# A change to a kernel

A Trainium2 kernel in raw Bass. Each change is traced through the code before it is run; then its result is given, and at the end why.

## The inputs

From the reference program:

~~~python
D_MODEL = 2048
BATCH = 1
SEQ = 512
DEPTH = 1
N_MIXERS = 2
NSA_HEADS = 16
NSA_GROUPS = 4
NSA_HEAD_DIM = 128
NSA_REP = NSA_HEADS // NSA_GROUPS
CMP_LEN = 32
CMP_STRIDE = 16
SEL_BLOCK = 64
N_SELECT = 16
WINDOW = 512
Q_BLOCK = 128
NSA_IN = NSA_HEADS * NSA_HEAD_DIM + 6 * NSA_GROUPS * NSA_HEAD_DIM + 3 * NSA_HEADS
ML_HEADS = 8
ML_V_DIM = D_MODEL // ML_HEADS
ML_QK_DIM = ML_V_DIM // 2
ML_CHUNK = 64
ML_IN = 2 * ML_HEADS * ML_QK_DIM + 2 * ML_HEADS * ML_V_DIM + 2 * ML_HEADS
D_FF = -(-8 * D_MODEL // (3 * 256)) * 256
EPS = 1e-6
NEG_INIT = -1e30
kernel_name = 'hybrid_nsa_mlstm_swiglu_trunk'
_drawn_inputs = setup_inputs
def setup_inputs(seed: int = 0) -> dict:
    key = jax.random.key(seed)
    ks = jax.random.split(key, 24)
    n_nsa = sum(1 for i in range(DEPTH) if i % N_MIXERS == 0)
    n_ml = sum(1 for i in range(DEPTH) if i % N_MIXERS == 1)
    dh = NSA_HEAD_DIM
    f32 = jnp.float32
    def nrm(k, shape, scale):
        return jax.random.normal(k, shape, f32) * scale
    f_bias = jnp.linspace(3.0, 6.0, ML_HEADS, dtype=f32)
    b_if = jnp.concatenate([nrm(ks[14], (n_ml, ML_HEADS), 0.1),
                            f_bias[None, :] + nrm(ks[15], (n_ml, ML_HEADS), 0.1)], axis=-1)
    return {
        'x': nrm(ks[0], (BATCH, SEQ, D_MODEL), 1.0),
        'norm_mix_g': 1.0 + nrm(ks[1], (DEPTH, D_MODEL), 0.02),
        'norm_ffn_g': 1.0 + nrm(ks[2], (DEPTH, D_MODEL), 0.02),
        'nsa_w_in': nrm(ks[3], (n_nsa, D_MODEL, NSA_IN), D_MODEL ** -0.5),
        'nsa_b_gate': nrm(ks[4], (n_nsa, 3 * NSA_HEADS), 0.1),
        'nsa_q_norm_g': 1.0 + nrm(ks[5], (n_nsa, dh), 0.02),
        'nsa_k_norm_g': 1.0 + nrm(ks[6], (n_nsa, 3, dh), 0.02),
        'nsa_cmp_pos': nrm(ks[7], (n_nsa, 2, CMP_LEN, dh), 0.1),
        'nsa_cmp_w1': nrm(ks[8], (n_nsa, 2, CMP_LEN * dh, dh), (CMP_LEN * dh) ** -0.5),
        'nsa_cmp_b1': nrm(ks[9], (n_nsa, 2, dh), 0.02),
        'nsa_cmp_w2': nrm(ks[10], (n_nsa, 2, dh, dh), dh ** -0.5),
        'nsa_w_out': nrm(ks[11], (n_nsa, NSA_HEADS * dh, D_MODEL), (NSA_HEADS * dh) ** -0.5),
        'ml_w_in': nrm(ks[12], (n_ml, D_MODEL, ML_IN), D_MODEL ** -0.5),
        'ml_b_if': b_if,
        'ml_out_norm_g': 1.0 + nrm(ks[13], (n_ml, ML_HEADS * ML_V_DIM), 0.02),
        'ml_w_out': nrm(ks[16], (n_ml, ML_HEADS * ML_V_DIM, D_MODEL), (ML_HEADS * ML_V_DIM) ** -0.5),
        'ffn_w_gate': nrm(ks[17], (DEPTH, D_MODEL, D_FF), D_MODEL ** -0.5),
        'ffn_w_up': nrm(ks[18], (DEPTH, D_MODEL, D_FF), D_MODEL ** -0.5),
        'ffn_w_down': nrm(ks[19], (DEPTH, D_FF, D_MODEL), D_FF ** -0.5),
    }
def setup_inputs(seed=0):
    import zlib
    import numpy as np
    out = dict(_drawn_inputs(seed))
    spreads = {}
    factors = {'norm_mix_g': 8.0,
     'norm_ffn_g': 3.832,
     'nsa_b_gate': 7.011,
     'nsa_q_norm_g': 8.0,
     'nsa_k_norm_g': 8.0,
     'nsa_cmp_b1': 8.0}
    for name, (base, spread) in spreads.items():
        noise = np.random.default_rng([zlib.crc32(name.encode()), seed]).standard_normal(out[name].shape)
        drawn = base * np.exp(spread * noise) if base else spread * noise
        out[name] = __import__('jax').numpy.asarray(drawn.astype(out[name].dtype))
    for name, factor in factors.items():
        out[name] = (out[name] * factor).astype(out[name].dtype)
    return out
~~~

## The kernel

This version passes the check below. Parts that the changes do not touch are left out, as marked.

~~~python
import concourse.bass as bass
from concourse import mybir
from contextlib import ExitStack
P = 128
S, D = 512, 2048
HEADS, GROUPS, DH = 16, 4, 128
REP = HEADS // GROUPS
CMP_LEN, CMP_STRIDE = 32, 16
N_CMP = (S - CMP_LEN) // CMP_STRIDE + 1
CPAD = 32
SEL_BLOCK, N_SELECT, WINDOW = 64, 16, 512
D_FF = 5632
EPS = 1e-6
MASKED = -2.0 ** 100
FLOOR = -2.0 ** 66
TT = S // P
# ... lines 17 to 23 left out
CMP_UNITS = 13
P0, P_UNITS = 2 * CMP_UNITS, 16
A0 = P0 + GROUPS * P_UNITS
# ... lines 27 to 40 left out
LAST_UNIT = (SLABS - 1, G_UNITS - 1)
LAST = GROUPS - 1
# ... lines 43 to 55 stand in the diff
assert sum(FILL_A, HEAD_FILL) + TAIL_A + [END_A] == list(range(48)) and len(FILL_A) == STEPS
def nsa_swiglu_block(nc, x, mix_g, ffn_g, w_in, b_gate, q_g, k_g, cmp_pos, cmp_w1, cmp_b1, cmp_w2,
# ... lines 58 to 60 left out
    NC4 = N_CMP * GROUPS
    ctx = ExitStack()
    with ctx:
        def sb(name, shape, dt=f32):
            return ctx.enter_context(nc.sbuf_tensor(name, shape, dt))
        def over(name, shape, at, dt=f32):
            return nc.alloc_sbuf_tensor_at(name, shape, dt, offset=at)
        def sem(name):
            return ctx.enter_context(nc.semaphore(name))
# ... lines 70 to 74 left out
        x2 = x_rows
        q_at = nc.sbuf_base
        qh, ql = sb("qh", [P, REP, S], f32r), sb("ql", [P, REP, S], f32r)
# ... lines 78 to 87 left out
        kst, vst = sb("kst", [P, 2, S]), sb("vst", [P, 2, S])
# ... lines 89 to 99 left out
        sq = sb("sq", [P, 2, S])
# ... lines 101 to 108 left out
        gains = sb("gains", [P, 3])
# ... lines 110 to 118 left out
        ptc = sb("ptc", [3 * CPAD, S], f32r)
        rqs, rqn, nrq = (sb(n, [P, REP * TT]) for n in ("rqs", "rqn", "nrq"))
# ... lines 121 to 124 left out
        ps = ctx.enter_context(nc.psum_tensor("ps", [P, 8, S], f32))
        def bank(b):
            return ps[:, b, :]
        rows_loaded, gain_loaded, gain2_loaded = sem("rows_loaded"), sem("gain_loaded"), sem("gain2_loaded")
        w2_loaded, bgate_loaded = sem("w2_loaded"), sem("bgate_loaded")
        x_loaded = [sem(f"x_loaded{t}") for t in range(TT)]
        x2_loaded = sem("x2_loaded")
        raw_loaded = [sem(f"raw_loaded{i}") for i in range(RAW)]
        hi_ready, lo_ready, units_used = sem("hi_ready"), sem("lo_ready"), sem("units_used")
        zeroed, consts_ready = sem("zeroed"), sem("consts_ready")
        vector_done = sem("vector_done")
        ones_ready, gain_banks, gain_ready = sem("ones_ready"), sem("gain_banks"), sem("gain_ready")
        ss_done, rms_den, rms_root, h_ready = sem("ss_done"), sem("rms_den"), sem("rms_root"), sem("h_ready")
        hT_banks, hT_hi, hT_lo = sem("hT_banks"), sem("hT_hi"), sem("hT_lo")
        rowsT_done, cols_ready, pos_hi, pos_lo = sem("rowsT_done"), sem("cols_ready"), sem("pos_hi"), sem("pos_lo")
        gateT_copied, gates_done = sem("gateT_copied"), sem("gates_done")
        gate_arg, gate_exp, gates_ready = sem("gate_arg"), sem("gate_exp"), sem("gates_ready")
        c_hi, c_lo, hb_ready, gelu_done = sem("c_hi"), sem("c_lo"), sem("hb_ready"), sem("gelu_done")
        kc_done, kc_sq, kc_raw, kcsum_done, kc_den = (sem(n) for n in ("kc_done", "kc_sq", "kc_raw", "kcsum_done", "kc_den"))
# ... lines 144 to 149 stand in the diff
        group_ready, cs_done, cs_ready, c_exp, pc_ready = (sem(n) for n in ("group_ready", "cs_done", "cs_ready", "c_exp", "pc_ready"))
        trc_done, ptc_hi, ptc_ready = sem("trc_done"), sem("ptc_hi"), sem("ptc_ready")
# ... lines 152 to 158 stand in the diff
        tile_done, m_tile = sem("tile_done"), sem("m_tile")
        down_loaded = [sem(f"down_loaded{i}") for i in range(4)]
        t3_loaded, t3_summed, t1_summed = sem("t3_loaded"), sem("t3_summed"), sem("t1_summed")
        sums_ready, m_sums = sem("sums_ready"), sem("m_sums")
        y_added, stored = sem("y_added"), sem("stored")
# ... lines 164 to 167 left out
        w1_v = cmp_w1[0].rearrange("t (j l p) c -> t j p l c", l=8, p=P)
        w_out_v = w_out[0].rearrange("(q k p) c -> q p k c", k=4, p=P)
# ... lines 170 to 175 stand in the diff
            def __init__(self, eng):
                self.eng, self.base, self.local, self.per, self.i = eng, 0, 0, 0, 0
# ... lines 178 to 180 left out
            def settle(self):
                wait(self.eng, vector_done, self.base + self.local, self.per, self.i)
# ... lines 183 to 190 left out
        def proj_bank(p, part):
            return 2 if isinstance(p, int) and p == 0 and part % 2 == 0 else 6
# ... lines 193 to 206 left out
        def _(sp):
# ... lines 208 to 255 left out
            def up_unit(n, s, i, j):
                b, q, w = j // 8, j % 8 // 2, (w_gate_v, w_up_v)[j % 2]
                src = w[q][:, :, bass.ds(i * 1024 + s * 512 + b * 256, 256)]
                for dst, half in k_halves(n, src, 4):
                    sp.dma_start(dst, half).then_inc(raw_loaded[n % RAW], 16)
            def down_block(r, s, i, quad):
# ... lines 262 to 264 left out
                for b in range(2):
                    src = w_down_v[c][:, bass.ds(i * 2 + s, 1), b, col:col + 512].rearrange("p s n -> p (s n)")
# ... lines 267 to 300 left out
        def _(pool):
# ... lines 302 to 319 left out
            pool.affine_select(out=causal_cmp[:, :, :], in_=causal_cmp[:, :, :], compare_op=ALU.is_ge,
                               fill=MASKED, base=-(CMP_LEN - 1), pattern=[[P, TT], [-CMP_STRIDE, CPAD]],
# ... lines 322 to 332 left out
            def group_roots(p):
                wait(pool, k_den, 1, 1, p)
                inverse_root(krr[:, :], k_root)
                for b in range(2):
                    wait(pool, q_den, b + 1, 2, p)
                    inverse_root(rqn[:, b * 2 * TT:(b + 1) * 2 * TT], rqn_ready)
            group_roots(0)
            with pool.Fori(0, LAST) as g:
                group_roots(g + 1)
            for t in range(TT):
# ... lines 343 to 348 stand in the diff
            for turn in range(2 * SLABS):
                pool.wait_ge(down_loaded[0], 32 * (turn + 1))
                pool.wait_ge(down_loaded[1], 32 * (turn + 1))
                pool.dma_start(down[:, 1, :], down[:, 0, :], accum_op=ALU.add).then_inc(t1_summed, 16)
                pool.wait_ge(down_loaded[3], 32 * (turn + 1))
                pool.wait_ge(t3_loaded, 32 * (turn + 1))
                pool.dma_start(t3[:, :], down[:, 3, :], accum_op=ALU.add).then_inc(t3_summed, 16)
        @block.scalar
        def _(act):
            def copy(dst, src):
                return nc.scalar.activation(dst, src, ACT.Copy)
            def square(dst, src):
                return nc.scalar.activation(dst, src, ACT.Square)
            def split(n, per=0, i=0):
                wait(act, raw_loaded[n % RAW], 32 * (n // RAW + 1), 32 * per // RAW, i)
                if n >= RING:
                    wait(act, units_used, n - RING + 1, per, i)
                copy(wh[:, n % RING, :], raw[:, n % RAW, :]).then_inc(hi_ready, 1)
# ... lines 367 to 389 left out
            for ty in range(2):
                for j in range(CMP_UNITS):
                    n = ty * CMP_UNITS + j
                    if j in (3, 7):
                        act.wait_ge(units_used, n + 1)
                        for grp in ((j - 3) // 2, (j - 3) // 2 + 1):
                            src = bank(grp).rearrange("p (c l) -> p l c", l=CMP_STRIDE)
                            copy(cbh[:, :, 1:-1, grp], src).then_inc(c_hi, 1)
                    if n == CMP_UNITS + 8:
                        act.wait_ge(units_used, n + 1)
                        copy(pbuf[:, 0, :], bank(5)).then_inc(gateT_copied, 1)
                    split(n + RING)
                    if n == CMP_UNITS:
                        act.wait_ge(kc_done, 1)
                        square(sq[:, 0, 0:NC4], bank(6)[:, 0:NC4]).then_inc(kc_sq, 1)
# ... lines 405 to 408 left out
                    if j == CMP_UNITS - 1:
                        act.wait_ge(hb_ready, ty + 1)
                        src = bank(4)[:, GROUPS:GROUPS + NC4]
                        if ty == 0:
                            dsts = [hdn[:, :, :].rearrange("p c g -> p (c g)")]
                        else:
                            src = src.rearrange("p (c g) -> p g c", g=GROUPS)
                            dsts = [hdn3[:, :, r, 0:N_CMP] for r in range(3)]
# ... lines 417 to 440 stand in the diff
            def values_split(p):
                wait(act, vst_ready, 2, 2, p)
# ... lines 443 to 456 stand in the diff
                    copy(vc[:, :, :].rearrange("p g d -> p (g d)"), bank(5)[0:3 * CPAD, :]).then_inc(vc_hi, 1)
                if u == 2:
# ... lines 459 to 463 left out
            def attention(g, fill, tail, last):
# ... lines 465 to 467 left out
                def probs(i):
                    nk = (i % TT + 1) * P
                    wait(act, nb_ready, i + 1, STEPS, g)
# ... lines 471 to 473 left out
                def pt_part(i):
                    wait(act, tr_done, i + 1, STEPS, g)
                    if i >= TT and i % TT == 0:
                        wait(act, pv_done, i // TT, 2 * REP, g)
# ... lines 478 to 480 left out
                def head_out(h):
                    wait(act, pv_done, 2 * (h + 1), 2 * REP, g)
                    if last:
                        copy(hTh[:, OWN + h, :], bank(1)).then_inc(own_hi, 1)
                    else:
                        copy(ot[:, bass.ds(g * REP + h, 1), :].rearrange("p a b -> p (a b)"), bank(1))\
                            .then_inc(o_ready, 1)
# ... lines 488 to 497 stand in the diff
                            split(P0 + P_UNITS + u + RING, P_UNITS, g)
                if last:
                    act.wait_ge(o_ready, OWN)
# ... lines 501 to 507 left out
                for i in range(1, STEPS + 1):
                    if i < STEPS:
                        probs(i)
                    if i == 1:
                        splits(ended(HEAD_FILL))
                    j = i - 1
                    if j % 8 == 0 and j < STEPS:
                        wait(act, trc_done, j // 8 + 1, REP, g)
                        copy(ptc[:, :], bank(0)[0:3 * CPAD, :]).then_inc(ptc_hi, 1)
# ... lines 517 to 535 stand in the diff
                    values_split(g + 1)
            for g in range(LAST):
                attention(g, FILL_P, TAIL_P, False)
            attention(LAST, FILL_A, TAIL_A, True)
            def hidden_part(c):
                for kk in range(4):
                    act.wait_ge(h2T_banks, 4 * c + kk + 1)
                    copy(hTh[:, 4 * c + kk, :], bank(kk + 4 * (c == 3))).then_inc(h2T_hi, 1)
            for c in range(4):
# ... lines 545 to 548 left out
                for t in range(TT):
                    act.wait_ge(x2b_added, 4 * c + 4)
                    if c or t:
                        act.wait_ge(x2_sq, 4 * c + t)
# ... lines 553 to 559 left out
            def down_split(n, s, i, j):
                turn, o = 2 * (s - 1) + j // QUAD, j % QUAD
                if o in (0, 1, 5):
                    r = (0, 2, 0, 0, 0, 3)[o]
                    wait(act, down_loaded[r], 32 * (turn + 1), 128, i)
                    src = down[:, r, :]
                elif o in (3, 4):
                    src, done = ((down[:, 1, :], t1_summed), (t3[:, :], t3_summed))[o - 3]
                    wait(act, done, 16 * (turn + 1), 64, i)
                else:
                    src, done = (down[:, 0, :], T2_DONE) if o == 2 else (down[:, 2, :], T4_DONE)
# ... lines 571 to 605 left out
        def _(dve):
            own = Own(dve)
            def lo(dst, src, hi, done):
                nc.vector.tensor_tensor(dst, src, hi.bitcast(f32), ALU.subtract).then_inc(done, 1)
# ... lines 610 to 643 left out
            for ty in range(2):
                for j in range(CMP_UNITS):
# ... lines 646 to 660 left out
                    if j in (3, 7):
                        for grp in ((j - 3) // 2, (j - 3) // 2 + 1):
                            dve.wait_ge(c_hi, 4 * ty + grp + 1)
                            src = bank(grp).rearrange("p (c l) -> p l c", l=CMP_STRIDE)
# ... lines 665 to 683 left out
                    if n == CMP_UNITS + 8:
                        dve.wait_ge(kc_hi, 1)
                        lo(kcl[:, :, 0:N_CMP], sq[:, 0, 0:NC4].rearrange("p (c g) -> p g c", g=GROUPS),
                           kch[:, :, 0:N_CMP], kc_lo)
                    if j == CMP_UNITS - 1:
                        dve.wait_ge(units_used, n + 1)
                        own.done(nc.vector.tensor_tensor(hb[:, ty:ty + 1], bank(4)[:, 0:1], cols[:, 64 + ty:65 + ty],
                                                         ALU.add))
# ... lines 692 to 702 stand in the diff
                    .then_inc(k_den, 1)
            def keys_diag(p):
                wait(dve, k_root, 1, 1, p)
                for j in range(8):
                    last = nc.vector.tensor_scalar(diag[:, j, :], ident[:, :], krr[:, j:j + 1], None, ALU.mult)
                last.then_inc(kdiag_ready, 1)
            def keys_norm(p, b):
# ... lines 710 to 723 stand in the diff
                lo(kl[:, :, :], kst[:, :, :], kh[:, :, :], k_lo)
            def values_split(p):
                wait(dve, v_hi, 1, 1, p)
# ... lines 727 to 734 stand in the diff
                    keys_diag(0)
# ... lines 736 to 747 stand in the diff
                    at = vc[CPAD:2 * CPAD, :, :].rearrange("p g d -> p (g d)")
                    lo(at, bank(5)[CPAD:2 * CPAD, :], at, vc_ready)
                if u == 2:
                    dve.wait_ge(gates_done, 1)
                    dve.wait_ge(bgate_loaded, 16)
                    nc.vector.tensor_tensor(gates[:, :, :], bank(4).rearrange("p (t c) -> p t c", t=TT)[:, :, P - NG:P],
                                            bgate[:, :].rearrange("p (a c) -> p a c", a=1).to_broadcast([P, TT, NG]),
                                            ALU.add).then_inc(gate_arg, 1)
# ... lines 756 to 765 left out
            def attention(g, fill, tail, last):
# ... lines 767 to 770 left out
                own.done(nc.vector.tensor_copy(gates_g[:, :, :], gates[:, :, bass.ds(g * (3 * REP), 3 * REP)]))
# ... lines 772 to 774 left out
                values_split(g)
                def first_out(q):
# ... lines 777 to 794 stand in the diff
                            split(P0 + P_UNITS + u + RING, P_UNITS, g)
                if last:
# ... lines 797 to 799 left out
                own.done(nc.vector.tensor_scalar(nrq[:, :], rqn[:, :], -1.0, None, ALU.mult))
                own.settle()
                wait(dve, s_done, 1, STEPS, g)
# ... lines 803 to 849 left out
                def weigh(i):
# ... lines 851 to 858 left out
                    if i == 0:
                        wait(dve, s_done, 2, STEPS, g)
                    nc.vector.tensor_scalar(pbuf[:, i % 2, 0:nk], pbuf[:, i % 2, 0:nk], wgt[:, e], gate, ALU.mult, ALU.mult)\
                        .then_inc(p_ready, 1)
                def pt_part(i):
                    wait(dve, pt_hi, i + 1, STEPS, g)
                    if i + 2 < STEPS:
                        wait(dve, s_done, i + 3, STEPS, g)
                    for (dst, src), (hi, _) in zip(pt_tiles(i, ptl), pt_tiles(i, pth)):
                        last_ = nc.vector.tensor_tensor(dst, src, hi.bitcast(f32), ALU.subtract)
# ... lines 869 to 872 left out
                    for q in range(2, OWN // 2):
                        first_out(q)
# ... lines 875 to 880 stand in the diff
                        maximum(i)
                    if i == 1:
                        compressed_weigh()
# ... lines 884 to 903 stand in the diff
                    if j == KSUM_AT - 1:
                        keys_den(g + 1)
# ... lines 906 to 914 left out
                        keys_split(g + 1)
                if last:
# ... lines 917 to 923 stand in the diff
            attention(LAST, FILL_A, TAIL_A, True)
            def hidden_part(c):
                for kk in range(4):
                    dve.wait_ge(h2T_hi, 4 * c + kk + 1)
                    lo(hTl[:, 4 * c + kk, :], bank(kk + 4 * (c == 3)), hTh[:, 4 * c + kk, :], h2T_lo)
            for c in range(4):
                for half in range(2):
                    u = 2 * c + half
                    dve.wait_ge(units_used, B0 + u + 1)
                    for b in range(2):
                        at = x2[:, 2 * b:2 * b + 2, u * 256:(u + 1) * 256]
                        nc.vector.tensor_tensor(at, at, bank(4 + 2 * half + b).rearrange("p (t c) -> p t c", t=2),
                                                ALU.add).then_inc(x2b_added, 1)
# ... lines 937 to 962 left out
            def add(out_, a, b):
                nc.vector.tensor_tensor(out_, a, b, ALU.add).then_inc(sums_ready, 1)
            def down_split(n, s, i, j):
# ... lines 966 to 972 left out
                src = (down[:, 0, :], down[:, 2, :], down[:, 0, :], down[:, 1, :], t3[:, :], down[:, 3, :], down[:, 2, :])[o]
# ... lines 974 to 1056 left out
        def _(pe):
            def mm(out_, a, b, start=False, stop=False):
                return nc.tensor.matmul(out_, a, b, start=start, stop=stop, skip_group_check=True)
# ... lines 1060 to 1063 left out
            def arrive(n, per=0, i=0):
                wait(pe, lo_ready, n + 1, per, i)
            def columns_half(n, q, half, bk):
                for kk in range(4):
                    k, at = 4 * q + kk, slice(kk * 256 + half * P, kk * 256 + half * P + P)
                    last = mm3(bank(bk), (wh[:, n % RING, at], wl[:, n % RING, at]), (hTh[:, k, :], hTl[:, k, :]),
# ... lines 1070 to 1075 stand in the diff
                    for kk in range(4):
                        k, at = 4 * q + kk, slice(kk * 256, (kk + 1) * 256)
                        ts = slice((2 * half + tt) * P, (2 * half + tt + 1) * P)
                        last = mm3(bank(bk)[:, tt * 256:(tt + 1) * 256], (hTh[:, k, ts], hTl[:, k, ts]),
                                   (wh[:, n % RING, at], wl[:, n % RING, at]),
# ... lines 1081 to 1086 stand in the diff
                    n = 4 * t + q
                    if n >= 8:
# ... lines 1089 to 1129 left out
            for ty in range(2):
                for j in range(CMP_UNITS):
# ... lines 1132 to 1168 left out
                    if n == CMP_UNITS + 6:
                        pe.wait_ge(kc_diag, 1)
                        mm(bank(7)[:, 0:NC4], inv128[0:NC4, :], sq[0:NC4, 0, 0:NC4], True, True).then_inc(kcb_done, 1)
            def proj_half(u, half, per, i, p):
# ... lines 1173 to 1175 left out
                if isinstance(p, int) and p == 0:
                    if u == 4:
                        wait(pe, vc_ready, 1)
                    if u == 8:
                        wait(pe, vst_ready, half + 1)
                    if u == 12:
                        wait(pe, kst_ready, half + 1)
                else:
                    if u == 4:
                        wait(pe, vst_ready, half + 1, 2, p)
                    if u == 8:
# ... lines 1187 to 1192 stand in the diff
                else:
                    columns_half(n, u % 4, half, bk)
            def keys_sums(p):
                wait(pe, ksq_ready, 2, 2, p)
                for j in range(8):
                    last = mm(bank(0)[:, j:j + 1], sq[:, j // TT, j % TT * P:(j % TT + 1) * P], inv128[:, 0:1], True, True)
                last.then_inc(ksum_done, 1)
            def keys_bcast(p, b):
# ... lines 1201 to 1203 left out
                for t in range(TT):
                    last = mm(bank(0)[:, t * P:(t + 1) * P], inv128[:, :], diag[:, b * TT + t, :], True, True)
# ... lines 1206 to 1216 stand in the diff
                if u == 1:
                    pe.wait_ge(gelu_done, 2)
                    pe.wait_ge(gateT_copied, 1)
                    for grp in range(GROUPS):
                        last = mm(bank(5)[0:3 * CPAD, grp * DH:(grp + 1) * DH],
# ... lines 1222 to 1237 left out
                    wait(pe, k_norm, 2)
                    queries_sums(0, 0)
# ... lines 1240 to 1247 stand in the diff
                        mm(bank(i // 8)[:, at:at + 2 * CPAD], qh[:, h, ts], kcg[:, :, :].rearrange("p n c -> p (n c)"),
                           start=True)
                        last = mm(bank(i // 8)[:, at:at + CPAD], ql[:, h, ts], kcg[:, 0, :], stop=True)
                    last.then_inc(cs_done, 1)
                def scores(i):
                    h, b, t = i // (2 * TT), i // TT % 2, i % TT
                    ts, nk, bk = slice(t * P, (t + 1) * P), (t + 1) * P, bank(2 + i % 2)
                    if i >= 2:
                        wait(pe, nb_ready, i - 1, STEPS, g)
                    mm3(bk[:, 0:nk], (qh[:, h, ts], ql[:, h, ts]), (kh[:, b, 0:nk], kl[:, b, 0:nk]), True, True)\
                        .then_inc(s_done, 1)
                def values(m):
                    h, b = m // 2, m % 2
                    if m == 0:
                        wait(pe, v_lo, 1, 1, g)
                    if b == 0:
                        wait(pe, ptc_ready, h + 1, REP, g)
                        if h and last_group:
                            pe.wait_ge(own_lo, h)
                        elif h:
                            wait(pe, o_ready, h, REP, g)
                        mm(bank(1), vcg[:, :], ptc[:, :], start=True)
                    wait(pe, pt_lo, TT * (m + 1), STEPS, g)
                    for k in range(TT):
                        vs, at = slice(b * DH, (b + 1) * DH), slice(PT_AT[k] + k, PT_AT[k] + TT)
# ... lines 1273 to 1275 left out
                    last.then_inc(pv_done, 1)
                def filler(w):
# ... lines 1278 to 1283 stand in the diff
                    c, q = u // 3, u % 3
                    if half == 0:
                        arrive(A0 + u)
# ... lines 1287 to 1293 stand in the diff
                scores(0)
                scores(1)
# ... lines 1296 to 1303 left out
                for i in range(STEPS):
# ... lines 1305 to 1309 left out
                    if i % 8 == 0:
                        h = i // 8
                        wait(pe, pc_ready, h + 1, REP, g)
                        if h:
                            wait(pe, ptc_ready, h, REP, g)
# ... lines 1315 to 1318 left out
                        for tt in range(TT):
                            last = nc.tensor.transpose(bank(0)[0:3 * CPAD, tt * P:(tt + 1) * P],
# ... lines 1321 to 1326 stand in the diff
                        ks = slice(k * P, (k + 1) * P)
                        last = nc.tensor.transpose(bank(4 + i % 2)[:, ks], pbuf[:, i % 2, ks], ident[:, :])
                    last.then_inc(tr_done, 1)
                    if i + 2 < STEPS:
# ... lines 1331 to 1333 left out
                    if i == KSUM_AT:
                        wait(pe, ptc_ready, KSUM_AT // 8 + 1, REP, g)
                        keys_sums(g + 1)
                    if i == KB_AT:
                        wait(pe, ptc_ready, KB_AT // 8 + 1, REP, g)
# ... lines 1339 to 1341 left out
                    if i == QSUM_AT:
                        wait(pe, ptc_ready, QSUM_AT // 8 + 1, REP, g)
# ... lines 1344 to 1352 left out
            def hidden_tiles(c):
# ... lines 1354 to 1356 left out
                if c == 3:
                    pe.wait_ge(x2b_added, 16)
# ... lines 1359 to 1362 left out
                    last.then_inc(h2T_banks, 1)
            pe.wait_ge(own_lo, REP)
# ... lines 1365 to 1371 stand in the diff
                    bk = 4 + 2 * (c % 2) + half
                    for tt in range(2):
# ... lines 1374 to 1379 left out
                last.then_inc(units_used, 1)
# ... lines 1381 to 1455 left out
~~~

## The check

Each version is built for the chip and then run in the instruction-level simulator with its race detector on. The run must end, and the outputs must be finite and agree with the reference within bounds. A version can fail by a data race, a semaphore race, a deadlock, NaN or inf, wrong values, a read of memory that it has not written, or a refusal by the build. The simulator fills memory that was never written with NaN and refuses most reads of bytes that still belong to an earlier tile.

## Change 1, to the kernel above

~~~diff
--- before.py
+++ after.py
@@ -43,13 +43,12 @@
 OWN = LAST * REP
 STEPS = REP * 2 * TT
 HEAD_FILL = [0, 1, 2, 3]
-FILL_P = [[4, 5, 6], [7], [], [8], [9], [], [10], [11], [12], [13], [14], [15], [], [], [16], [17],
-          [18], [19], [20], [21], [22, 23], [], [24], [25], [26], [], [27], [28], [], [], [29], [30]]
+FILL_P = [[4, 5, 6], [7], [8], [9], [10], [], [11], [12], [13], [], [14], [15], [16], [], [17], [18],
+          [19], [], [20], [21], [22], [], [23], [24], [25], [], [26], [27], [28], [], [29], [30]]
 TAIL_P = [31]
 FILL_A = [[4, 5], []] + [[h + 6 * c for h in half] for c in range(6) for half in ([6, 7], [8, 9], [10, 11], [])] \
     + [[42], [43], [], [], [44], [45]]
 TAIL_A, END_A = [46], 47
-V_AT, K_AT, Q_AT = (next(i for i, f in enumerate(FILL_P) if u in f) for u in (7, 15, 23))
 KSUM_AT, KB_AT, KB2_AT, QSUM_AT, KSPLIT_AT = 13, 17, 19, 26, STEPS - 2
 assert S // SEL_BLOCK <= N_SELECT and WINDOW >= S
 assert sum(FILL_P, HEAD_FILL) + TAIL_P == list(range(2 * P_UNITS)) and len(FILL_P) == STEPS
@@ -144,6 +143,7 @@
         kc_root, kc_diag, kcb_done, kc_norm = sem("kc_root"), sem("kc_diag"), sem("kcb_done"), sem("kc_norm")
         kc_hi, kc_lo, vc_done, vc_hi, vc_ready = (sem(n) for n in ("kc_hi", "kc_lo", "vc_done", "vc_hi", "vc_ready"))
         vst_ready, ksq_ready, kst_ready, ksum_done = sem("vst_ready"), sem("ksq_ready"), sem("kst_ready"), sem("ksum_done")
+        first_halves = sem("first_halves")
         k_den, k_root, kdiag_ready, kb_done, k_norm = (sem(n) for n in ("k_den", "k_root", "kdiag_ready", "kb_done", "k_norm"))
         q_hi, q_lo, qsq_ready, qsum_done = sem("q_hi"), sem("q_lo"), sem("qsq_ready"), sem("qsum_done")
         q_den, rqn_ready, k_hi, k_lo, v_hi, v_lo = (sem(n) for n in ("q_den", "rqn_ready", "k_hi", "k_lo", "v_hi", "v_lo"))
@@ -152,7 +152,7 @@
         s_done, nb_ready, exp_done, p_ready = sem("s_done"), sem("nb_ready"), sem("exp_done"), sem("p_ready")
         tr_done, pt_hi, pt_lo, pv_done, o_ready = (sem(n) for n in ("tr_done", "pt_hi", "pt_lo", "pv_done", "o_ready"))
         ot_hi, ot_lo, own_hi, own_lo = sem("ot_hi"), sem("ot_lo"), sem("own_hi"), sem("own_lo")
-        x2a_added, x2b_added, x2_sq = sem("x2a_added"), sem("x2b_added"), sem("x2_sq")
+        x2_staged, x2a_added, x2b_added, x2_sq = sem("x2_staged"), sem("x2a_added"), sem("x2b_added"), sem("x2_sq")
         h2_ready, h2T_banks, h2T_hi, h2T_lo = sem("h2_ready"), sem("h2T_banks"), sem("h2T_hi"), sem("h2T_lo")
         r2_den, r2_root, r2_diag, rb_done = sem("r2_den"), sem("r2_root"), sem("r2_diag"), sem("rb_done")
         gs_ready, silu_done, m_ready, m_hi, m_lo = (sem(n) for n in ("gs_ready", "silu_done", "m_ready", "m_hi", "m_lo"))
@@ -170,6 +170,10 @@
         w_down_v = w_down[0].rearrange("(s b c p) n -> c p s b n", b=2, c=2, p=P)
         def wait(eng, s, base, per=0, i=0):
             eng.wait_ge(s, i * per + base if per else base)
+        def late(fill, j):
+            return ended(w for w in fill[j] if w % 8 != 7) + (ended(w for w in fill[j - 1] if w % 8 == 7) if j else [])
+        def part_halves(fill, j):
+            return [(w // 8, w % 2) for w in fill[j] if w % 8 >= 6]
         def ended(halves):
             return [w // 2 for w in halves if w % 2]
         class Own:
@@ -343,6 +347,7 @@
                 if t < OWN // TT:
                     pool.wait_ge(ot_lo, 2 * t + 2)
                 pool.dma_start(x2[:, t, :], x[0, t * P:(t + 1) * P, :]).then_inc(x2_loaded, 16)
+            pool.wait_ge(x2a_added, 16)
             pool.dma_start(gain_row[:, :], ffn_g.to_broadcast([P, D])).then_inc(gain2_loaded, 16)
             pool.wait_ge(r2_den, 1)
             inverse_root(rr[:, :], r2_root)
@@ -417,24 +422,33 @@
                         for dst in dsts:
                             last = nc.scalar.activation(dst, src, ACT.Gelu_apprx_tanh, bias=hb[:, ty:ty + 1])
                         last.then_inc(gelu_done, 1)
-            def values_out(per, i, p):
-                wait(act, units_used, P0 + 4, per, i)
-                for b in range(2):
-                    copy(vst[:, b, :], bank(proj_bank(p, 0) + b)).then_inc(vst_ready, 1)
-            def keys_out(per, i, p):
-                wait(act, units_used, P0 + 8, per, i)
-                for b in range(2):
-                    square(sq[:, b, :], bank(proj_bank(p, 1) + b)).then_inc(ksq_ready, 1)
-            def queries_out(per, i, p, h0):
-                wait(act, units_used, P0 + 12 + 2 * h0, per, i)
+            def part_done(part, half, per, i, p):
+                if half == 0:
+                    wait(act, first_halves, part + 1, 4, p)
+                else:
+                    wait(act, units_used, P0 + 4 * part + 4, per, i)
+            def values_out(per, i, p, half):
+                part_done(0, half, per, i, p)
+                copy(vst[:, half, :], bank(proj_bank(p, 0) + half)).then_inc(vst_ready, 1)
+            def keys_out(per, i, p, half):
+                part_done(1, half, per, i, p)
+                square(sq[:, half, :], bank(proj_bank(p, 1) + half)).then_inc(ksq_ready, 1)
+            def queries_out(per, i, p, h0, half):
+                part_done(2 + h0 // 2, half, per, i, p)
+                src = bank(proj_bank(p, 2 + h0 // 2) + half)
+                copy(qh[:, h0 + half, :], src).then_inc(q_hi, 1)
                 if h0 == 0:
                     wait(act, kb_done, 2, 2, p)
                 else:
                     wait(act, qsum_done, 1, 2, p)
-                for h in (h0, h0 + 1):
-                    src = bank(proj_bank(p, 2 + h0 // 2) + h - h0)
-                    copy(qh[:, h, :], src).then_inc(q_hi, 1)
-                    square(sq[:, h - h0, :], src).then_inc(qsq_ready, 1)
+                square(sq[:, half, :], src).then_inc(qsq_ready, 1)
+            def part_out(per, i, p, part, half):
+                if part == 0:
+                    values_out(per, i, p, half)
+                elif part == 1:
+                    keys_out(per, i, p, half)
+                else:
+                    queries_out(per, i, p, 2 * part - 4, half)
             def keys_split(p):
                 wait(act, k_norm, 2, 2, p)
                 copy(kh[:, :, :], kst[:, :, :]).then_inc(k_hi, 1)
@@ -443,14 +457,9 @@
                 copy(vh[:, :, :].rearrange("p t c -> p (t c)"), vst[:, :, :].rearrange("p a s -> p (a s)"))\
                     .then_inc(v_hi, 1)
             for u in range(P_UNITS):
-                if u == 3:
-                    values_out(0, 0, 0)
-                if u == 7:
-                    keys_out(0, 0, 0)
-                if u == 11:
-                    queries_out(0, 0, 0, 0)
-                if u == 15:
-                    queries_out(0, 0, 0, 2)
+                if u % 4 == 3:
+                    for half in range(2):
+                        part_out(0, 0, 0, u // 4, half)
                 split(P0 + u + RING)
                 if u == 1:
                     act.wait_ge(vc_done, 1)
@@ -488,10 +497,22 @@
                 def first_out(q):
                     copy(hTh[:, 2 * q:2 * q + 2, :], ot[:, 2 * q:2 * q + 2, :]).then_inc(ot_hi, 1)
                 def after(j):
-                    ends = () if last else (V_AT, K_AT, Q_AT)
-                    return ([] if j in ends else ended(fill[j])) + (ended(fill[j - 1]) if j - 1 in ends else [])
+                    return ended(fill[j]) if last else late(fill, j)
+                def stage(u, half):
+                    c = u // 3
+                    act.wait_ge(units_used, A0 + u + 1)
+                    if half == 0 and c == 0:
+                        act.wait_ge(k_lo, GROUPS)
+                    elif half == 0 and c == 1:
+                        act.wait_ge(v_lo, GROUPS)
+                    elif half == 0:
+                        act.wait_ge(x2a_added, 2 * c - 2)
+                    copy((vst if c % 2 else kst)[:, half, :], bank(6 + half)).then_inc(x2_staged, 1)
                 def splits(units):
                     for u in units:
+                        if last and u % 3 == 2:
+                            stage(u, 0)
+                            stage(u, 1)
                         if last:
                             split(A0 + u + RING)
                         else:
@@ -517,19 +538,16 @@
                     pt_part(j)
                     if j >= 8 and j % 8 == 0:
                         head_out(j // 8 - 1)
-                    if not last and j == V_AT:
-                        values_out(P_UNITS, g + 1, g + 1)
-                    if not last and j == K_AT:
-                        keys_out(P_UNITS, g + 1, g + 1)
-                    if not last and j == Q_AT:
-                        queries_out(P_UNITS, g + 1, g + 1, 0)
+                    if not last:
+                        for part, half in part_halves(fill, j):
+                            part_out(P_UNITS, g + 1, g + 1, part, half)
                     splits(after(j))
                     if not last:
                         if j == KSPLIT_AT:
                             wait(act, s_done, STEPS, STEPS, g)
                             keys_split(g + 1)
                 if not last:
-                    queries_out(P_UNITS, g + 1, g + 1, 2)
+                    part_out(P_UNITS, g + 1, g + 1, 3, 1)
                 head_out(REP - 1)
                 splits(ended(tail + [END_A] if last else tail))
                 if not last:
@@ -692,11 +710,10 @@
                         own.settle()
                         nc.vector.tensor_tensor(hb[:, ty:ty + 1], bank(4)[:, S // 4:S // 4 + 1], hb[:, ty:ty + 1],
                                                 ALU.add).then_inc(hb_ready, 1)
-            def keys_out(p):
-                for b in range(2):
-                    wait(dve, ksq_ready, b + 1, 2, p)
-                    nc.vector.tensor_scalar(kst[:, b, :], bank(proj_bank(p, 1) + b), gains[:, 1 + b:2 + b], None, ALU.mult)\
-                        .then_inc(kst_ready, 1)
+            def keys_out(p, half):
+                wait(dve, ksq_ready, half + 1, 2, p)
+                nc.vector.tensor_scalar(kst[:, half, :], bank(proj_bank(p, 1) + half), gains[:, 1 + half:2 + half], None,
+                                        ALU.mult).then_inc(kst_ready, 1)
             def keys_den(p):
                 wait(dve, ksum_done, 1, 1, p)
                 nc.vector.tensor_scalar(krr[:, :], bank(0)[:, 0:8], EPS, P ** -2.0, ALU.add, ALU.mult)\
@@ -710,14 +727,18 @@
                 wait(dve, kst_ready, 2, 2, p)
                 wait(dve, kb_done, b + 1, 2, p)
                 nc.vector.tensor_tensor(kst[:, b, :], kst[:, b, :], bank(0), ALU.mult).then_inc(k_norm, 1)
-            def queries_out(p, h0):
-                for h in (h0, h0 + 1):
-                    wait(dve, qsq_ready, h + 1, 4, p)
-                    lo(ql[:, h, :], bank(proj_bank(p, 2 + h0 // 2) + h - h0), qh[:, h, :], q_lo)
+            def queries_out(p, h0, half):
+                wait(dve, q_hi, h0 + half + 1, 4, p)
+                lo(ql[:, h0 + half, :], bank(proj_bank(p, 2 + h0 // 2) + half), qh[:, h0 + half, :], q_lo)
+            def part_out(p, part, half):
+                if part == 1:
+                    keys_out(p, half)
+                if part > 1:
+                    queries_out(p, 2 * part - 4, half)
             def queries_den(p, h0):
                 wait(dve, qsum_done, h0 // 2 + 1, 2, p)
                 at = slice(h0 * TT, (h0 + 2) * TT)
-                nc.vector.tensor_scalar(rqn[:, at], bank(0)[:, at], EPS, float(DH), ALU.add, ALU.mult)\
+                nc.vector.tensor_scalar(rqn[:, at], bank(0 if h0 == 0 else 5)[:, at], EPS, float(DH), ALU.add, ALU.mult)\
                     .then_inc(q_den, 1)
             def keys_split(p):
                 wait(dve, k_hi, 1, 1, p)
@@ -727,8 +748,9 @@
                 lo(vl[:, :, :].rearrange("p t c -> p (t c)"), vst[:, :, :].rearrange("p a s -> p (a s)"),
                    vh[:, :, :].rearrange("p t c -> p (t c)"), v_lo)
             for u in range(P_UNITS):
-                if u == 7:
-                    keys_out(0)
+                if u % 4 == 3:
+                    for half in range(2):
+                        part_out(0, u // 4, half)
                 if u == 8:
                     keys_den(0)
                 if u == 9:
@@ -736,12 +758,8 @@
                 if u == 10:
                     keys_norm(0, 0)
                     keys_norm(0, 1)
-                if u == 11:
-                    queries_out(0, 0)
                 if u == 13:
                     queries_den(0, 0)
-                if u == 15:
-                    queries_out(0, 2)
                 split(P0 + u + RING)
                 if u == 1:
                     dve.wait_ge(vc_hi, 1)
@@ -777,18 +795,18 @@
                     dve.wait_ge(ot_hi, q + 1)
                     lo(hTl[:, 2 * q:2 * q + 2, :], ot[:, 2 * q:2 * q + 2, :], hTh[:, 2 * q:2 * q + 2, :], ot_lo)
                 def after(j):
-                    ends = () if last else (V_AT, K_AT, Q_AT)
-                    return ([] if j in ends else ended(fill[j])) + (ended(fill[j - 1]) if j - 1 in ends else [])
+                    return ended(fill[j]) if last else late(fill, j)
                 def splits(units):
                     for u in units:
                         if last and u % 3 == 2:
                             if u == 2:
                                 dve.wait_ge(x2_loaded, 16 * TT)
-                            dve.wait_ge(units_used, A0 + u + 1)
+                            c = u // 3
                             for b in range(2):
-                                at = x2[:, 2 * b:2 * b + 2, u // 3 * 256:(u // 3 + 1) * 256]
-                                nc.vector.tensor_tensor(at, at, bank(6 + b).rearrange("p (t c) -> p t c", t=2),
-                                                        ALU.add).then_inc(x2a_added, 1)
+                                dve.wait_ge(x2_staged, 2 * c + b + 1)
+                                at, src = x2[:, 2 * b:2 * b + 2, c * 256:(c + 1) * 256], (vst if c % 2 else kst)[:, b, :]
+                                nc.vector.tensor_tensor(at, at, src.rearrange("p (t c) -> p t c", t=2), ALU.add)\
+                                    .then_inc(x2a_added, 1)
                         if last:
                             split(A0 + u + RING)
                         else:
@@ -875,6 +893,10 @@
                 for i in range(1, STEPS + 2):
                     if i <= STEPS:
                         weigh(i - 1)
+                    if i % 8 == 2:
+                        wait(dve, ptc_hi, i // 8 + 1, REP, g)
+                        at = ptc[2 * CPAD:, :]
+                        lo(at, bank(0)[2 * CPAD:3 * CPAD, :], at, ptc_ready)
                     if i >= 2:
                         pt_part(i - 2)
                     if i < STEPS:
@@ -884,20 +906,15 @@
                         splits(ended(HEAD_FILL))
                     if i % 8 == 7 and i < STEPS - 1:
                         compressed_thrice(i // 8 + 1)
-                    if i % 8 == 1 and i < STEPS:
-                        wait(dve, ptc_hi, i // 8 + 1, REP, g)
-                        at = ptc[2 * CPAD:, :]
-                        lo(at, bank(0)[2 * CPAD:3 * CPAD, :], at, ptc_ready)
                     if i < 2:
                         continue
                     j = i - 2
                     if last and j >= 8 and j % 8 == 0:
                         dve.wait_ge(own_hi, j // 8)
                         lo(hTl[:, OWN + j // 8 - 1, :], bank(1), hTh[:, OWN + j // 8 - 1, :], own_lo)
-                    if not last and j == K_AT:
-                        keys_out(g + 1)
-                    if not last and j == Q_AT:
-                        queries_out(g + 1, 0)
+                    if not last:
+                        for part, half in part_halves(fill, j):
+                            part_out(g + 1, part, half)
                     splits(after(j))
                     if last:
                         continue
@@ -917,7 +934,7 @@
                     dve.wait_ge(own_hi, REP)
                     lo(hTl[:, OWN + REP - 1, :], bank(1), hTh[:, OWN + REP - 1, :], own_lo)
                 else:
-                    queries_out(g + 1, 2)
+                    part_out(g + 1, 3, 1)
                 splits(ended(tail + [END_A] if last else tail))
             for g in range(LAST):
                 attention(g, FILL_P, TAIL_P, False)
@@ -1070,6 +1087,8 @@
                                k == 0, k == KD - 1)
                 if half:
                     last.then_inc(units_used, 1)
+                elif P0 <= n < A0 and q == 3:
+                    last.then_inc(first_halves, 1)
                 return last
             def tokens_half(n, q, half, bk, k_all=KD):
                 for tt in range(2):
@@ -1081,6 +1100,8 @@
                                    q == 0 and kk == 0 and tt == 0, k == k_all - 1)
                 if half:
                     last.then_inc(units_used, 1)
+                elif P0 <= n < A0 and q == 3:
+                    last.then_inc(first_halves, 1)
             def hidden_columns(t):
                 pe.wait_ge(h_ready, t + 1)
                 for q in range(4):
@@ -1187,6 +1208,7 @@
                         wait(pe, kst_ready, half + 1, 2, p)
                     if u == 12:
                         wait(pe, q_lo, half + 1, 4, p)
+                        wait(pe, qsq_ready, half + 1, 4, p)
                 bk = proj_bank(p, u // 4) + half
                 if u < 4:
                     tokens_half(n, u % 4, half, bk)
@@ -1206,11 +1228,9 @@
                 last.then_inc(kb_done, 1)
             def queries_sums(p, h0):
                 wait(pe, qsq_ready, h0 + 2, 4, p)
-                if h0:
-                    wait(pe, q_den, 1, 2, p)
                 for h in (h0, h0 + 1):
                     for t in range(TT):
-                        last = mm(bank(0)[:, h * TT + t:h * TT + t + 1], sq[:, h - h0, t * P:(t + 1) * P],
+                        last = mm(bank(0 if h0 == 0 else 5)[:, h * TT + t:h * TT + t + 1], sq[:, h - h0, t * P:(t + 1) * P],
                                   inv128[:, 0:1], True, True)
                 last.then_inc(qsum_done, 1)
             for u in range(P_UNITS):
@@ -1240,8 +1260,11 @@
             def attention(g, fill, tail, last_group):
                 def compressed_scores():
                     wait(pe, group_ready, 1, 1, g)
-                    wait(pe, q_den, 2, 2, g)
-                    wait(pe, v_hi, 1, 1, g)
+                    wait(pe, q_den, 1, 2, g)
+                    if g:
+                        pe.wait_ge(o_ready, g * REP)
+                    else:
+                        pe.wait_ge(v_hi, 1)
                     for i in range(REP * TT):
                         h, t = i // TT, i % TT
                         ts, at = slice(t * P, (t + 1) * P), i % 8 * 2 * CPAD
@@ -1278,6 +1301,7 @@
                     u, half = w // 2, w % 2
                     if u == 0:
                         wait(pe, q_lo, 3 + half, 4, g)
+                        wait(pe, qsq_ready, 3 + half, 4, g)
                     if not last_group:
                         proj_half(u, half, P_UNITS, g + 1, g + 1)
                         return
@@ -1287,7 +1311,7 @@
                         if c == 0:
                             pe.wait_ge(ot_lo, 2 * q + 2)
                     if q == 0 and c:
-                        pe.wait_ge(x2a_added, 2 * (c - 1) + half + 1)
+                        pe.wait_ge(x2_staged, 2 * (c - 1) + half + 1)
                     tokens_half(A0 + u, q, half, 6 + half, 12)
                 wait(pe, k_lo, 1, 1, g)
                 wait(pe, q_lo, 2, 4, g)
@@ -1321,6 +1345,8 @@
                                                        pc3[:, tt, :, :].rearrange("p r c -> p (r c)"), ident[:, :])
                         last.then_inc(trc_done, 1)
                     wait(pe, p_ready, i + 1, STEPS, g)
+                    if i == 1:
+                        wait(pe, q_den, 2, 2, g)
                     if i >= 2:
                         wait(pe, pt_lo, i - 1, STEPS, g)
                     for k in range(t + 1):
@@ -1365,7 +1391,7 @@
             for c in range(8):
                 arrive(B0 + c)
                 if c == 1:
-                    pe.wait_ge(x2a_added, 16)
+                    pe.wait_ge(x2_staged, 16)
                 if c >= 2:
                     pe.wait_ge(x2b_added, 2 * (c - 2) + 2)
                 for half in range(2):
~~~

### Trace

1. The diff in order.
 - `FILL_P` is re-spaced and `V_AT, K_AT, Q_AT` are deleted.
 - Semaphores `first_halves` and `x2_staged` are new; `late` and `part_halves` are new helpers.
 - Pool waits `x2a_added` 16 before the `gain_row` DMA.
 - ACT handles values, keys and queries one half at a time. The `qh` copy moves ahead of the `kb_done`/`qsum_done` wait.
 - ACT `stage` copies banks 6 and 7 into `kst`/`vst`.
 - DVE `keys_out` is halved. DVE `queries_out` waits `q_hi` instead of `qsq_ready`.
 - DVE second `queries_den` reads bank 5. The x2 adds read the staged copy. The `ptc` lo moves from i%8==1 to i%8==2.
 - PE increments `first_halves`, waits `qsq_ready` at u==12 and u==0, puts the second query sums in bank 5, and has new waits in `compressed_scores`, at i==1 and at B0.

2. Fill positions. The new list puts halves 6,7 at index 0,1; 14,15 at 10,11; 22,23 at 20,22; 30 at 31; 31 in the tail. Indices 0 to 31 hold 4..30 once each, so both asserts hold. `late` at j=2 gives unit 3 (from 7), at j=3 unit 4 (from 9), at j=12 unit 7, at j=23 unit 11, at j=24 unit 12. Units are split in order, none lost. Leftover uses of `V_AT` would be name errors; both printed `after` functions and the ACT/DVE uses are rewritten.

3. `first_halves` counts. With q==3 and half 0 in both `columns_half` and `tokens_half`, each part of a group gives one, four per group. `wait(act, first_halves, part + 1, 4, p)` matches. The compression loop's units have n below P0=26, and last-group filler and the FFN's units have n at least A0, so no stray increments. The line setting n in `proj_half` is left out.

4. Can `vst` be overwritten for g+1 while DVE still reads it for g? ACT writes it at j=0, after `pt_part(0)` waits `tr_done` 1. PE's transpose waits `p_ready` 1, which DVE raises in `weigh(0)`, after `values_split(g)`. Ordered.

5. `qh` for g+1: head 0 is written at ACT j=20, when PE scores read head 2 (i=16..23). Head 1 follows at j=22. Head 2 is written at j=31, when its scores (up to i=23) are long past. Safe.

6. Deadlock trial around u==12. PE index 24 (half 25) waits `q_lo` 2 and `qsq_ready` 2. These need ACT j=22 and DVE j=22, that is DVE i=24. That trip needs `s_done` 25, issued by PE at i=22, and `exp_done` for 23. `kb_done` 2 comes at PE i=19, before j=20. Half 8 at index 2 needs `vst_ready` 1 from j=0; half 16 at index 12 needs DVE j=10. No cycle.

7. `ptc` lo: i=2,10,18,26 give counts 1 to 4. PE at i=17 (`KB_AT`) needs `ptc_ready` 3, raised in DVE i=18 just after `weigh(17)`, whose `p_ready` PE already needs. At 26 it needs 4, raised at i=26. Meets every trip.

8. Staging. `stage` for c waits `x2a_added` 2c-2, which is both adds of c-2, the last readers of the same buffer. c=0 waits `k_lo` 4 and c=1 `v_lo` 4. PE waits `x2_staged` 2(c-1)+half+1 before reusing the bank; 8 chunks make 16, matching B0. The buffers are [P,2,512] float32 and a bank is 512 words, so shapes fit. DVE adds to chunk 7 before `x2b` reads it: DVE's `lo_ready` from the splits after the add reaches PE through `arrive`, provided RING is at most 8; its value is left out.

9. Bank 5 for the second query sums: columns 8..15 are both written and read. The i==1 wait on `q_den` 2 keeps the first odd transpose off it. Its placement after the old transposes is in lines left out.

10. `compressed_scores` now waits only `q_den` 1, yet reads `ql` of heads 2 and 3. Whether `group_ready` comes from DVE after those writes is left out. Bank 1 is covered by `o_ready` g*REP. No fault can be rested on this.

11. The halved `queries_out`. ACT issues `copy(qh[:, h0 + half, :], src).then_inc(q_hi, 1)`, then, after a wait on `kb_done` or `qsum_done`, `square(sq[:, half, :], src)`, still reading bank `proj_bank + half`. DVE now has `wait(dve, q_hi, h0 + half + 1, 4, p)` followed by `lo(ql..., bank(...) + half)`. Are the square and the lo ordered? Formerly DVE waited `qsq_ready`, raised by the square itself, so the bank had one reader at a time.

12. Run it for p=1, part 2, half 0: at j=20 ACT copies bank 6 and raises `q_hi` to 5. `kb_done` is already 4, since PE passed i=19, so the square of bank 6 follows at once. DVE, on reaching j=20, passes on `q_hi` 5 and reads all 128 partitions of bank 6. No wait on either side separates the two reads; the new `qsq_ready` waits sit on PE only and protect the next write. The same holds for bank 2 at p=0 and for part 3.

13. Does read against read count? The Trainium skill's PSUM page says two different engines on one bank and 32-partition quadrant at once raise a collision, with ScalarE reads against VectorE reads included, and readers mostly get wrong data. By contrast `keys_out` on DVE still waits `ksq_ready`, though its arithmetic needs no square; the wait keeps the two readers apart there.

14. Weighing. Counts, fills, buffer reuse and deadlock close on printed lines, except for the left-out lines named above. What stands open is the unordered pair of ACT and DVE on one PSUM bank, met first in the initial projection of group 0 at u==11. A detector that counts only pairs with a write would let it through, which keeps a pass plausible. The forecast is a PSUM bank conflict.

Verdict before the run: it fails with a data race (chance of passing: 42 in 100).

### Result

The version failed with a data race.

~~~text
PsumBankConflict: PSUM bank conflict (core 0): DVE READ(ps) and the earlier Activation READ(ps) both use PSUM bank 2, partitions 0-31, and nothing orders them: the earlier instruction is Activation instruction #84 and engine DVE is only synchronized with Activation instructions through #83.
Prior Instruction I-1708 : ACT Activation wait:S[kb_done]>=2 out=[dt.float32@sq_set:[[1024, 128], [1, 512]]] in=[dt.float32@ps_set+1024:[[4096, 128], [1, 512]], 0, 1, 0] func=ActivationFunctionType.Square  update:S[qsq_ready]++1
Current Instruction I-3794 : DVE TensorTensor wait:S[q_hi]>=1 out=[dt.float32r@ql_set:[[2048, 128], [1, 512]]] in=[dt.float32@ps_set+1024:[[4096, 128], [1, 512]], dt.float32@qh_set:[[2048, 128], [1, 512]]] op=AluOpType.subtract  update:S[q_lo]++1
~~~

## Trying a fix

Steps 11 and 12 found it: Activation's Square (I-1708, after `kb_done` 2) and DVE's subtract (I-3794, after `q_hi` 1) both read bank 2 at p=0. DVE must wait for the square's `qsq_ready`; the same line serves part 3 and every group.

~~~diff
--- before.py
+++ after.py
@@ -729,5 +729,5 @@
                 nc.vector.tensor_tensor(kst[:, b, :], kst[:, b, :], bank(0), ALU.mult).then_inc(k_norm, 1)
             def queries_out(p, h0, half):
-                wait(dve, q_hi, h0 + half + 1, 4, p)
+                wait(dve, qsq_ready, h0 + half + 1, 4, p)
                 lo(ql[:, h0 + half, :], bank(proj_bank(p, 2 + h0 // 2) + half), qh[:, h0 + half, :], q_lo)
             def part_out(p, part, half):
~~~

The square raises `qsq_ready` after the copy on the same engine, so one wait covers both the bank and `qh`, and `q_lo` now implies that both readers are done. The new risk is a cycle through `kb_done` or `qsum_done`; in group 0 DVE already waits for both earlier, and later PE raises them at i=19 and i=26. Left-out lines around bank 5 and the staged adds could still hide a second fault. A pass is likelier. Chance of passing: 79 in 100.

The patched version passed the check.

The run confirms the new wait; the patched version was not run on a chip. The patch cures the fault: the subtract now follows the square in every group. It gives up the early start on `q_hi`, so DVE's subtract no longer overlaps the square or its wait on `kb_done` or `qsum_done`. PE's two added `qsq_ready` waits now follow from `q_lo`. The forecast's places i=19 and i=26 rest on `KB2_AT` and `QSUM_AT`; the PE calls there stand on left-out lines.

## Why change 1 failed

The deciding rule is on the Trainium skill's PSUM page: two engines on one bank and quadrant at the same time collide, ScalarE reads against VectorE reads included, with an error and mostly wrong data. The check asks for an order between the two reads; on a chip (not run) the harm comes where they overlap in time. Before the change, DVE's wait on `qsq_ready` put its read after the square, the later of ACT's two reads.

The trace in hindsight. Steps 11 and 12 decided it and hold. Step 14 placed the fault at u == 11 of group 0, which the message's wait on `q_hi` 1 bears out.

Step 12's worked trip (p = 1, bank 6, `q_hi` 5, `kb_done` 4) recounts correctly, but the first run stopped before it.

The result settles step 14's doubt about a detector counting only pairs with a write: a read-read pair is reported. Steps 3, 8, 9 and 10 left points on unprinted lines. Those lines are not in the repair, and the patched version passed the check with them unchanged.

To carry over. When a wait is moved to an earlier semaphore so that a consumer starts sooner, list every later access the producing engine still makes to that PSUM bank; a ScalarE read beside a VectorE read of the same bank and quadrant needs an order too.
